# A change to a kernel

A Trainium2 kernel in Tile for eight cores. Each change is traced through the code before it is run; then its result is given, and at the end why.

## The inputs

From the reference program:

~~~python
D_MODEL = 1024
BATCH = 1
SEQ = 2048
DEPTH = 1
N_MIXERS = 4
BLOCK = 128
EPS = 1e-6
SB_HEADS = 16
SB_HEAD_DIM = D_MODEL // SB_HEADS
SB_WIDTH = SB_HEADS * SB_HEAD_DIM
GM_WIDTH = 2 * D_MODEL
GM_CHUNK = 128
GM_GROUPS = 16
CV_WIDTH = 2 * D_MODEL
CV_KERNEL = 31
FX_HEADS = 16
FX_HEAD_DIM = D_MODEL // FX_HEADS
FX_WIDTH = FX_HEADS * FX_HEAD_DIM
kernel_name = "hybrid_sb_gmlp_conv_fox_trunk"
_drawn_inputs = setup_float32
def setup_float32(seed: int = 0) -> dict:
    key = jax.random.key(0)
    ks = iter(jax.random.split(key, 32))
    nA, nB, nC, nD = _layer_counts()
    f32 = jnp.float32
    def nrm(shape, scale):
        return jax.random.normal(next(ks), shape, f32) * scale
    def gain(n, width):
        return 1.0 + nrm((n, width), 0.02)
    d_in = D_MODEL ** -0.5
    return {
        "x": nrm((BATCH, SEQ, D_MODEL), 1.0),
        "a_norm": gain(nA, D_MODEL),
        "a_w_in": nrm((nA, D_MODEL, 4 * SB_WIDTH), d_in),
        "a_w_out": nrm((nA, SB_WIDTH, D_MODEL), SB_WIDTH ** -0.5),
        "b_norm": gain(nB, D_MODEL),
        "b_w_in": nrm((nB, D_MODEL, 3 * GM_WIDTH), d_in),
        "b_v_ln_g": gain(nB, GM_WIDTH),
        "b_v_ln_b": nrm((nB, GM_WIDTH), 0.02),
        "b_w_s": nrm((nB, GM_GROUPS, GM_CHUNK, GM_CHUNK), GM_CHUNK ** -0.5),
        "b_b_s": 1.0 + nrm((nB, GM_GROUPS, GM_CHUNK), 0.1),
        "b_w_out": nrm((nB, GM_WIDTH, D_MODEL), GM_WIDTH ** -0.5),
        "c_norm": gain(nC, D_MODEL),
        "c_w_in": nrm((nC, D_MODEL, 3 * CV_WIDTH), d_in),
        "c_conv_w": nrm((nC, CV_KERNEL, CV_WIDTH), CV_KERNEL ** -0.5),
        "c_conv_b": nrm((nC, CV_WIDTH), 0.02),
        "c_ln_g": gain(nC, CV_WIDTH),
        "c_ln_b": nrm((nC, CV_WIDTH), 0.02),
        "c_w_out": nrm((nC, CV_WIDTH, D_MODEL), CV_WIDTH ** -0.5),
        "d_norm": gain(nD, D_MODEL),
        "d_w_in": nrm((nD, D_MODEL, 4 * FX_WIDTH + FX_HEADS), d_in),
        "d_b_f": 3.0 + nrm((nD, FX_HEADS), 0.5),
        "d_w_out": nrm((nD, FX_WIDTH, D_MODEL), FX_WIDTH ** -0.5),
        "final_norm": 1.0 + nrm((D_MODEL,), 0.02),
    }
def setup_float32(seed=0):
    import zlib
    import numpy as np
    out = dict(_drawn_inputs(seed))
    spreads = {}
    factors = {'a_norm': 4.658, 'final_norm': 2.825}
    for name, (base, spread) in spreads.items():
        noise = np.random.default_rng([zlib.crc32(name.encode()), seed]).standard_normal(out[name].shape)
        drawn = base * np.exp(spread * noise) if base else spread * noise
        out[name] = __import__('jax').numpy.asarray(drawn.astype(out[name].dtype))
    for name, factor in factors.items():
        out[name] = (out[name] * factor).astype(out[name].dtype)
    return out
def setup_inputs():
    return {k: jnp.asarray(v).astype(jnp.bfloat16) for k, v in setup_float32(0).items()}
~~~

## The kernel

This version passes the check below.

~~~python
from contextlib import ExitStack
from concourse import mybir
import concourse.bass as bass
from concourse.masks import make_identity
BF = mybir.dt.bfloat16
F32 = mybir.dt.float32
I32 = mybir.dt.int32
ACT = mybir.ActivationFunctionType
ALU = mybir.AluOpType
AX = mybir.AxisListType
ENG = mybir.EngineType
GR = [list(range(8))]
NC = 4
UNITS = [(0, 0, 512), (1, 0, 512), (2, 0, 512), (3, 0, 256), (3, 256, 256)]
NU = len(UNITS)
NEG = -1.0e30
TSTICK = 32.0
def input_shard_spec():
    return {}
def kernel(tc, ins, outs):
    nc = tc.nc
    out = outs[0]
    x, a_norm, w_in, w_out, fnorm = ins["x"], ins["a_norm"], ins["a_w_in"], ins["a_w_out"], ins["final_norm"]
    pid = nc.sync.partition_id()
    with ExitStack() as es:
        cst = es.enter_context(tc.sbuf_pool(name="cst", bufs=1))
        wk = es.enter_context(tc.sbuf_pool(name="wk", bufs=2))
        psZ = es.enter_context(tc.psum_pool(name="psZ", bufs=1))
        psP = es.enter_context(tc.psum_pool(name="psP", bufs=3))
        psO = es.enter_context(tc.psum_pool(name="psO", bufs=1))
        psM = es.enter_context(tc.psum_pool(name="psM", bufs=2))
        def T(shape, dt, name):
            return cst.tile(shape, dt, name=name)
        x0 = [T([128, 1024], BF, f"x0{t}") for t in range(4)]
        for t in range(4):
            nc.sync.dma_start(out=x0[t][:], in_=x[0, 128 * t:128 * t + 128, :])
        an = T([8, 128], BF, "an")
        nc.scalar.dma_start(out=an[:], in_=a_norm[0, :].rearrange("(k p) -> k p", p=128))
        wt = {}
        for nm in "qkvg":
            wt[nm] = T([128, 8, 128], BF, "w" + nm)
        def load_w(nm):
            s = "qkvg".index(nm)
            nc.sync.dma_start(out=wt[nm][:], in_=w_in[0, :, bass.ds(pid * 128 + 1024 * s, 128)]
                              .rearrange("(k p) m -> p k m", p=128))
        xt = [T([128, 1024], BF, "xt0"), T([64, 1024], BF, "xt1")]
        def load_xt(c):
            p, a = (c - 1) // 2, (c - 1) % 2
            nc.sync.dma_start(out=xt[p][64 * a:64 * a + 64, :], in_=x[0, bass.ds(pid * 64 + 512 * c, 64), :])
        load_w("q")
        load_xt(1)
        load_xt(2)
        load_w("k")
        load_w("g")
        load_w("v")
        load_xt(3)
        fold = [1024 // n for c, o, n in UNITS]
        xr = [T([128, 1024 // H], BF, f"xr{u}") for u, H in enumerate(fold)]
        for u, (c, o, n) in enumerate(UNITS):
            M, W = 128 // fold[u], 1024 // fold[u]
            for h in range(fold[u]):
                nc.sync.dma_start(out=xr[u][M * h:M * h + M, :],
                                  in_=x[0, bass.ds(pid * M + 512 * c + o, M), W * h:W * h + W])
        wo = T([128, 8, 1024], BF, "wo")
        fn = {H: T([128, 1024 // H], BF, f"fn{H}") for H in sorted(set(fold))}
        def late_loads():
            for k in range(0, 8, 4):
                nc.scalar.dma_start(out=wo[:, k:k + 4, :], in_=w_out[0, 128 * k:128 * k + 512, :].rearrange("(k p) d -> p k d", p=128))
            for H, t in fn.items():
                m, w = 128 // H, 1024 // H
                for h in range(H):
                    nc.scalar.dma_start(out=t[m * h:m * h + m, :], in_=fnorm[w * h:w * h + w].partition_broadcast(m))
        ident = T([128, 128], BF, "ident")
        make_identity(nc, ident[:])
        cst_half = T([128, 1], F32, "mhalf")
        nc.vector.memset(cst_half[:], -0.5)
        mask = T([128, 4, 64], BF, "mask")
        nc.vector.memset(mask[:], 0.0)
        for a in range(2):
            nc.gpsimd.affine_select(out=mask[64 * a:64 * a + 64], in_=mask[64 * a:64 * a + 64], pattern=[[0, 4], [1, 64]],
                                    compare_op=ALU.is_gt, fill=NEG, base=0, channel_multiplier=-1)
        negm = T([128, 64], BF, "negm")
        nc.vector.memset(negm[:], NEG)
        tri = [T([128, 128], BF, f"tri{a}") for a in range(2)]
        for a in range(2):
            nc.vector.memset(tri[a][:], -1.0)
            nc.gpsimd.affine_select(out=tri[a][:], in_=tri[a][:], pattern=[[-1, 128]], compare_op=ALU.is_gt,
                                    fill=0.0, base=0, channel_multiplier=1)
        nc.vector.memset(tri[0][64:128, 0:64], 0.0)
        nc.vector.memset(tri[0][0:64, 64:128], -1.0)
        nones = T([128, 128], BF, "nones")
        nc.vector.memset(nones[:], -1.0)
        fsum = {H: T([128, 128], F32, f"fsum{H}") for H in sorted(set(fold))}
        def fold_sums():
            for H, t in fsum.items():
                nc.gpsimd.memset(t[:], 0.0)
                for i in range(-H + 1, H):
                    nc.gpsimd.affine_select(out=t[:], in_=t[:], pattern=[[-1, 128]], compare_op=ALU.not_equal,
                                            fill=1.0, base=i * (128 // H), channel_multiplier=1)
        wrm = T([128, 512], BF, "wrm")
        nc.vector.memset(wrm[:], 1.0)
        xT = [None] + [T([128, 8, 8, 64], BF, f"xT{c}") for c in range(1, 4)]
        oall = [T([128, 8, n // 8], BF, f"oall{u}") for u, (c, o, n) in enumerate(UNITS)]
        big = [T([128, 8, 1024 // H], BF, f"big{u}") for u, H in enumerate(fold)]
        cc = es.enter_context(tc.collective(replica_groups=GR, sems=3 + 2 * NU,
                                            shared_outs=[t[:] for t in xT[1:] + oall + big]))
        sems = list(cc.sems)
        def exchange(dst, src, **pat):
            r = sems.pop()
            n = cc.remote_dma_broadcast_einops(dst, src, remote_sem=r, **pat)
            cc.wait_inc(r, n, acquire=[dst])
        def rstd_of(ss, name, n=128, w=1):
            r = wk.tile([128, w], F32, name=name + "_ms")
            nc.gpsimd.tensor_scalar(out=r[0:n], in0=ss, scalar1=1.0 / 1024, scalar2=1e-6, op0=ALU.mult, op1=ALU.add)
            q = wk.tile([128, w], F32, name=name + "_rs")
            nc.gpsimd.tensor_tensor(out=q[0:n], in0=r[0:n], in1=cst_half[0:n].to_broadcast([n, w]), op=ALU.pow)
            return q
        gcol = T([128, 8, 1], BF, "gcol")
        gcolf = T([128, 8], F32, "gcolf")
        def gain_columns():
            gps_ = psM.tile([128, 8], BF, name="gps", tag="m")
            nc.tensor.transpose(gps_[:], an[:], ident[0:8, 0:8])
            nc.vector.tensor_copy(gcol[:, :, 0], gps_[:])
            nc.vector.tensor_copy(gcolf[:], gps_[:])
        st = [dict() for _ in range(NC)]
        un = [dict() for _ in range(NU)]
        xT0 = [T([128, 4, 512], BF, f"xT0{i}") for i in range(2)]
        ss0 = T([128, 4], F32, "ss0")
        rb0 = T([128, 512], F32, "rb0")
        def warmup(n):
            W = psO.tile([128, 512], F32, name="W", tag="O")
            for _ in range(n):
                nc.tensor.matmul(W[:], lhsT=wrm[:, 0:128], rhs=wrm[:], start=True, stop=True)
        ps0 = {}
        def square0(t):
            junk = wk.tile([128, 1024], BF, name="junk")
            nc.scalar.activation(out=junk[:], in_=x0[t][:], func=ACT.Square, accum_out=ss0[:, t:t + 1])
        def start0(t):
            if t < 3:
                tp = psP.tile([128, 8, 128], BF, name="tp", tag="pp")
                tps = [tp[:, 0:4, :], tp[:, 4:8, :]]
            else:
                tps = [psZ.tile([128, 4, 128], BF, name=f"tpz{i}", tag=f"Z{i}")[:] for i in range(2)]
            for k in range(8):
                nc.tensor.transpose(tps[k // 4][:, k % 4, :], x0[t][:, 128 * k:128 * k + 128], ident[:])
            cs = slice(128 * t, 128 * t + 128)
            for i in range(2):
                if t == 3 and i == 1:
                    for k in range(4):
                        nc.scalar.activation(out=xT0[1][:, k, cs], in_=tps[1][:, k, :], func=ACT.Copy, scale=gcolf[:, 4 + k:5 + k])
                else:
                    nc.vector.tensor_tensor(out=xT0[i][:, :, cs], in0=tps[i],
                                            in1=gcol[:, 4 * i:4 * i + 4].to_broadcast([128, 4, 128]), op=ALU.mult)
        def proj0(nm, t):
            cs = slice(128 * t, 128 * t + 128)
            if nm not in ps0:
                ps0[nm] = psM.tile([128, 512], F32, name="ps0" + nm, tag="m")
                st[0]["ps" + nm] = ps0[nm]
            for k in range(8):
                nc.tensor.matmul(ps0[nm][:, cs], lhsT=wt[nm][:, k, :], rhs=xT0[k // 4][:, k % 4, cs], start=(k == 0), stop=(k == 7),
                                 skip_group_check=True)
        rs0 = [None]
        def rstd0():
            rs = rstd_of(ss0[:], "n0", w=4)
            rs0[0] = rs
            hi = wk.tile([128, 4], BF, name="rshi", bufs=1)
            lo = wk.tile([128, 4], BF, name="rslo", bufs=1)
            nc.vector.tensor_copy(hi[:], rs[:])
            nc.vector.tensor_tensor(out=lo[:], in0=rs[:], in1=hi[:], op=ALU.subtract)
            rb = psP.tile([128, 512], F32, name="rb", tag="pp")
            for t in range(4):
                for i, part in enumerate((hi, lo)):
                    nc.tensor.matmul(rb[:, 128 * t:128 * t + 128], lhsT=part[:, t:t + 1].to_broadcast([128, 128]), rhs=ident[:],
                                     start=(i == 0), stop=(i == 1), skip_group_check=True)
            rs0.append(rb)
        n1 = [dict() for _ in range(2)]
        def s1_square(p):
            n = xt[p].shape[0]
            junk = wk.tile([128, 1024], BF, name="junk")
            ss = wk.tile([128, 1], F32, name="ss")
            nc.scalar.activation(out=junk[0:n], in_=xt[p][:], func=ACT.Square, accum_out=ss[0:n])
            n1[p]["rs"] = rstd_of(ss[0:n], "n1", n)
        def s1_scale(p):
            n = xt[p].shape[0]
            xn = wk.tile([128, 1024], BF, name="xn")
            nc.vector.tensor_scalar(out=xn[0:n], in0=xt[p][:], scalar1=n1[p]["rs"][0:n], scalar2=None, op0=ALU.mult)
            n1[p]["xn"] = xn
        def s1_transpose(p):
            n = xt[p].shape[0]
            tp = psP.tile([128, 8, n], BF, name="tp", tag="pp")
            for k in range(8):
                nc.tensor.transpose(tp[:, k, :], n1[p]["xn"][0:n, 128 * k:128 * k + 128], ident[0:n, 0:n])
            n1[p]["tp"] = tp
        def s1_send(c):
            p, a = (c - 1) // 2, (c - 1) % 2
            src = T([128, 8, 64], BF, f"ags{c}")
            nc.vector.tensor_tensor(out=src[:], in0=n1[p]["tp"][:, :, 64 * a:64 * a + 64],
                                    in1=gcol[:].to_broadcast([128, 8, 64]), op=ALU.mult)
            exchange(xT[c][:], src[:], repeat="R p k t -> S p R k t")
        def xcols(c, k):
            return xT0[k // 4][:, k % 4, :] if c == 0 else xT[c][:, :, k, :]
        flg = T([128, NC * 8], F32, "flg")
        def qk_proj(c, nm):
                s = st[c]
                ps = psP.tile([128, 512], F32, name="pp" + nm, tag="pp")
                for k in range(8):
                    nc.tensor.matmul(ps[:], lhsT=wt[nm][:, k, :], rhs=xcols(c, k), start=(k == 0), stop=(k == 7))
                s["ps" + nm] = ps
                evac(c, nm)
        def evac(c, nm):
                s = st[c]
                ps = s["ps" + nm]
                sb = T([128, 512], BF, f"{nm}T{c}")
                if c == 0:
                    nc.vector.scalar_tensor_tensor(out=sb[:], in0=ps[:], scalar=0.125 if nm == "q" else 1.0, in1=rb0[:],
                                                   op0=ALU.mult, op1=ALU.mult)
                elif nm == "q":
                    nc.vector.tensor_scalar(out=sb[:], in0=ps[:], scalar1=0.125, scalar2=None, op0=ALU.mult)
                else:
                    nc.scalar.activation(out=sb[:], in_=ps[:], func=ACT.Copy)
                s[nm] = sb
        def v_proj(c):
            s = st[c]
            ps = psP.tile([128, 4, 128], F32, name="ppv", tag="pp")
            for b in range(4):
                for k in range(8):
                    if c == 0:
                        nc.tensor.matmul(ps[:, b, :], lhsT=xT0[k // 4][:, k % 4, 128 * b:128 * b + 128], rhs=wt["v"][:, k, :],
                                         start=(k == 0), stop=(k == 7))
                    else:
                        for a in range(2):
                            nc.tensor.matmul(ps[64 * a:64 * a + 64, b, :], lhsT=xT[c][:, 2 * b + a, k, :], rhs=wt["v"][:, k, :],
                                             start=(k == 0), stop=(k == 7), skip_group_check=True)
            sb = T([128, 4, 128], BF, f"v{c}")
            if c == 0:
                for b in range(4):
                    nc.vector.tensor_scalar(out=sb[:, b], in0=ps[:, b], scalar1=rs0[0][:, b:b + 1], scalar2=0.5,
                                            op0=ALU.mult, op1=ALU.mult)
            else:
                nc.scalar.activation(out=sb[:], in_=ps[:], func=ACT.Copy, scale=0.5)
            s["v"] = sb
            vb = T([128, 4, 128], BF, f"vb{c}")
            nc.vector.tensor_copy(vb[0:64], sb[0:64])
            nc.vector.tensor_copy(vb[64:128, 1:4], sb[64:128, 0:3])
            if c == 0:
                nc.vector.memset(vb[64:128, 0], 0.0)
            else:
                nc.vector.tensor_copy(vb[64:128, 0], st[c - 1]["v"][64:128, 3])
            s["vb"] = vb
        def g_proj(c):
            s = st[c]
            ps = psP.tile([128, 512], F32, name="ppg", tag="pp")
            for k in range(8):
                nc.tensor.matmul(ps[:], lhsT=wt["g"][:, k, :], rhs=xcols(c, k), start=(k == 0), stop=(k == 7))
            s["gps"] = ps
            if c == 0:
                gs = wk.tile([128, 512], F32, name="gs", bufs=1)
                nc.vector.tensor_tensor(out=gs[:], in0=ps[:], in1=rb0[:], op=ALU.mult)
                s["gps"] = gs
        def g_gate(c):
            s = st[c]
            th = wk.tile([128, 512], F32, name="th")
            nc.scalar.activation(out=th[:], in_=s["gps"][:], func=ACT.Tanh, scale=0.5)
            sg = T([128, 512], F32, f"sg{c}")
            nc.vector.scalar_tensor_tensor(out=sg[:], in0=th[:], scalar=1.0, in1=s["gps"][:], op0=ALU.add, op1=ALU.mult)
            s["sg"] = sg
        def par(ap, a):
            return ap.rearrange("p (b a t) -> p a b t", a=2, t=64)[:, a]
        def scores(c):
            o, n = 0, 512
            s = m = st[c]
            Z = [psZ.tile([128, 512], F32, name=f"Z{h}", tag=f"Z{h}") for h in range(2)]
            m["Z"] = Z
            hs = [slice(0, 64), slice(64, 128)]
            q, k = s["q"], s["k"]
            seen = set()
            js = list(range(o // 64, (o + n) // 64)) + [o // 64 - 1]
            for j in js:
                a = j % 2
                lo, hi = max(64 * j, o), min(64 * j + 128, o + n)
                for h in range(2):
                    if j >= 0:
                        lhsT, rhs = k[hs[h], 64 * j:64 * j + 64], q[hs[h], lo:hi]
                    elif c > 0:
                        lhsT, rhs = st[c - 1]["k"][hs[h], 448:512], q[hs[h], lo:hi]
                    else:
                        lhsT, rhs = ident[hs[h], hs[h]], negm[hs[h], :]
                    nc.tensor.matmul(Z[h][64 * a:64 * a + 64, lo - o:hi - o], lhsT=lhsT, rhs=rhs,
                                     start=(h, a) not in seen, stop=False, skip_group_check=True)
                    seen.add((h, a))
            for a in range(2):
                for h in range(2):
                    nc.tensor.matmul(par(Z[h][64 * a:64 * a + 64, 0:n], a), lhsT=ident[hs[h], hs[h]], rhs=mask[hs[h], 0:n // 128],
                                     start=False, stop=False, skip_group_check=True)
            m["sp"], m["sb"] = [], []
            for h in range(2):
                sp = wk.tile([128, 512], F32, name=f"sp{h}")
                nc.scalar.activation(out=sp[:, 0:n], in_=Z[h][:, 0:n], func=ACT.Softplus)
                sb = wk.tile([128, 512], BF, name=f"sb{h}")
                nc.vector.tensor_copy(sb[:, 0:n], sp[:, 0:n])
                m["sp"].append(sp)
                m["sb"].append(sb)
        def tris(c):
            o, n = 0, 512
            m = st[c]
            m["w"] = []
            for h in range(2):
                for a in range(2):
                    nc.tensor.matmul(par(m["Z"][h][:, 0:n], a), lhsT=tri[a][:], rhs=par(m["sb"][h][:, 0:n], a),
                                     start=False, stop=True, skip_group_check=True)
            F = psM.tile([128, 8], F32, name="F", tag="m")
            for h in range(2):
                for b in range(n // 128):
                    nc.tensor.matmul(F[:, n // 128 * h + b:n // 128 * h + b + 1], lhsT=m["sb"][h][:, 128 * b:128 * b + 128],
                                     rhs=nones[:, 0:1], start=True, stop=True, skip_group_check=True)
            for h in range(2):
                lw = wk.tile([128, 512], F32, name=f"lw{h}")
                nc.vector.tensor_tensor(out=lw[:, 0:n], in0=m["Z"][h][:, 0:n], in1=m["sp"][h][:, 0:n], op=ALU.subtract)
                w = wk.tile([128, 512], BF, name=f"w{h}")
                nc.scalar.activation(out=w[:, 0:n], in_=lw[:, 0:n], func=ACT.Exp)
                m["w"].append(w)
            f0 = c * 8 + o // 64
            nc.vector.tensor_copy(flg[:, f0:f0 + n // 64], F[:, 0:n // 64])
        def av(c):
            s = st[c]
            O = psO.tile([128, 512], F32, name="O")
            for u, (uc, o, n) in enumerate(UNITS):
                if uc != c:
                    continue
                for j in range(o // 64, (o + n) // 64):
                    for h in range(2):
                        hs = slice(64 * h, 64 * h + 64)
                        cs = slice(64 * j, 64 * j + 64)
                        vv = s["v"] if j % 2 else s["vb"]
                        nc.tensor.matmul(O[hs, cs], lhsT=vv[:, j // 2, hs], rhs=s["w"][h][:, cs], start=True, stop=True,
                                         skip_group_check=True)
                og = T([128, n], BF, f"og{u}")
                nc.vector.tensor_tensor(out=og[:], in0=O[:, o:o + n], in1=s["sg"][:, o:o + n], op=ALU.mult)
                exchange(oall[u][:], og[:], rearrange="R p (S f) -> S p R f")
        def outp(u):
            m, H = un[u], fold[u]
            M, W = 128 // H, 1024 // H
            Y = psM.tile([128, W], F32, name="Y", tag="m")
            for k in range(8):
                for h in range(H):
                    nc.tensor.matmul(Y[M * h:M * h + M, :], lhsT=oall[u][:, k, :], rhs=wo[:, k, W * h:W * h + W],
                                     start=(k == 0), stop=(k == 7), skip_group_check=True, tile_position=(0, M * h))
            r = wk.tile([128, W], F32, name="r")
            nc.vector.tensor_tensor(out=r[:], in0=Y[:], in1=xr[u][:], op=ALU.add)
            junk = wk.tile([128, W], BF, name="junk2")
            ss = wk.tile([128, 1], F32, name="ss2")
            nc.scalar.activation(out=junk[:], in_=r[:], func=ACT.Square, accum_out=ss[:])
            m["r"], m["ss"] = r, ss
        def fin(u):
            c, o, n = UNITS[u]
            m, H = un[u], fold[u]
            W = 1024 // H
            pr = psM.tile([128, 1], F32, name="pr", tag="m")
            nc.tensor.matmul(pr[:], lhsT=fsum[H][:], rhs=m["ss"][:], start=True, stop=True)
            ms = wk.tile([128, 1], F32, name="ss3")
            nc.vector.tensor_copy(ms[:], pr[:])
            rs = rstd_of(ms[:], "n2")
            y = T([128, W], BF, f"y{u}")
            nc.vector.scalar_tensor_tensor(out=y[:], in0=m["r"][:], scalar=rs[:], in1=fn[H][:], op0=ALU.mult, op1=ALU.mult)
            exchange(big[u][:], y[:], repeat="R p f -> S p R f")
            t0 = 512 * c + o
            for h in range(H):
                M = 128 // H
                nc.sync.dma_start(out=out[0, t0:t0 + n, :].rearrange("(r t) (a f) -> a t r f", r=8, a=H)[h],
                                  in_=big[u][M * h:M * h + M])
        with tc.manual_schedule(engines={ENG.PE, ENG.Activation, ENG.Pool, ENG.DVE}):
            warmup(5)
            gain_columns()
            for t in range(4):
                square0(t)
            start0(0)
            warmup(1)
            start0(1)
            start0(2)
            warmup(1)
            start0(3)
            for t in range(4):
                proj0("q", t)
            proj0("k", 0)
            rstd0()
            proj0("k", 1)
            s1_square(0)
            s1_scale(0)
            proj0("k", 2)
            s1_transpose(0)
            s1_send(1)
            proj0("k", 3)
            nc.vector.tensor_copy(rb0[:], rs0[1][:])
            evac(0, "q")
            evac(0, "k")
            s1_send(2)
            s1_square(1)
            g_proj(0)
            scores(0)
            g_gate(0)
            late_loads()
            v_proj(0)
            fold_sums()
            tris(0)
            s1_scale(1)
            s1_transpose(1)
            s1_send(3)
            for c in range(1, 4):
                qk_proj(c, "q")
                if c > 1:
                    fin(c - 2)
                qk_proj(c, "k")
                av(c - 1)
                if c < 3:
                    g_proj(c)
                    scores(c)
                    g_gate(c)
                    v_proj(c)
                    outp(c - 1)
                    tris(c)
            scores(3)
            g_proj(3)
            g_gate(3)
            tris(3)
            v_proj(3)
            outp(2)
            av(3)
            fin(2)
            outp(3)
            fin(3)
            outp(4)
            fin(4)
~~~

## The check

Each version is built for the chip and then run in the instruction-level simulator with its race detector on. The run must end, and the outputs must be finite and agree with the reference within bounds. A version can fail by a data race, a semaphore race, a deadlock, NaN or inf, wrong values, a read of memory that it has not written, or a refusal by the build. The simulator fills memory that was never written with NaN and refuses most reads of bytes that still belong to an earlier tile. Tile gives a tile its slot at its first write; tiles of one tag take their slots in the order in which the code first writes them, while other ready work may be reordered; a deadlock over slots is found when the kernel is built.

## Change 1, to the kernel above

~~~diff
--- before.py
+++ after.py
@@ -96,7 +96,7 @@
                 nc.gpsimd.memset(t[:], 0.0)
                 for i in range(-H + 1, H):
                     nc.gpsimd.affine_select(out=t[:], in_=t[:], pattern=[[-1, 128]], compare_op=ALU.not_equal,
-                                            fill=1.0, base=i * (128 // H), channel_multiplier=1)
+                                            fill=1.0 / 1024, base=i * (128 // H), channel_multiplier=1)
         wrm = T([128, 512], BF, "wrm")
         nc.vector.memset(wrm[:], 1.0)
         xT = [None] + [T([128, 8, 8, 64], BF, f"xT{c}") for c in range(1, 4)]
@@ -261,8 +261,11 @@
             s = st[c]
             th = wk.tile([128, 512], F32, name="th")
             nc.scalar.activation(out=th[:], in_=s["gps"][:], func=ACT.Tanh, scale=0.5)
+            s["th"] = th
+        def g_mul(c):
+            s = st[c]
             sg = T([128, 512], F32, f"sg{c}")
-            nc.vector.scalar_tensor_tensor(out=sg[:], in0=th[:], scalar=1.0, in1=s["gps"][:], op0=ALU.add, op1=ALU.mult)
+            nc.vector.scalar_tensor_tensor(out=sg[:], in0=s["th"][:], scalar=1.0, in1=s["gps"][:], op0=ALU.add, op1=ALU.mult)
             s["sg"] = sg
         def par(ap, a):
             return ap.rearrange("p (b a t) -> p a b t", a=2, t=64)[:, a]
@@ -357,9 +360,10 @@
             W = 1024 // H
             pr = psM.tile([128, 1], F32, name="pr", tag="m")
             nc.tensor.matmul(pr[:], lhsT=fsum[H][:], rhs=m["ss"][:], start=True, stop=True)
-            ms = wk.tile([128, 1], F32, name="ss3")
-            nc.vector.tensor_copy(ms[:], pr[:])
-            rs = rstd_of(ms[:], "n2")
+            ms = wk.tile([128, 1], F32, name="n2_ms")
+            nc.vector.tensor_scalar(out=ms[:], in0=pr[:], scalar1=1e-6, scalar2=None, op0=ALU.add)
+            rs = wk.tile([128, 1], F32, name="n2_rs")
+            nc.gpsimd.tensor_tensor(out=rs[:], in0=ms[:], in1=cst_half[:], op=ALU.pow)
             y = T([128, W], BF, f"y{u}")
             nc.vector.scalar_tensor_tensor(out=y[:], in0=m["r"][:], scalar=rs[:], in1=fn[H][:], op0=ALU.mult, op1=ALU.mult)
             exchange(big[u][:], y[:], repeat="R p f -> S p R f")
@@ -381,14 +385,14 @@
             start0(3)
             for t in range(4):
                 proj0("q", t)
+            rstd0()
             proj0("k", 0)
-            rstd0()
-            proj0("k", 1)
             s1_square(0)
             s1_scale(0)
-            proj0("k", 2)
             s1_transpose(0)
             s1_send(1)
+            proj0("k", 1)
+            proj0("k", 2)
             proj0("k", 3)
             nc.vector.tensor_copy(rb0[:], rs0[1][:])
             evac(0, "q")
@@ -398,19 +402,21 @@
             g_proj(0)
             scores(0)
             g_gate(0)
+            s1_scale(1)
             late_loads()
             v_proj(0)
             fold_sums()
             tris(0)
-            s1_scale(1)
-            s1_transpose(1)
-            s1_send(3)
+            g_mul(0)
             for c in range(1, 4):
                 qk_proj(c, "q")
+                if c == 1:
+                    s1_transpose(1)
+                    s1_send(3)
+                qk_proj(c, "k")
+                av(c - 1)
                 if c > 1:
                     fin(c - 2)
-                qk_proj(c, "k")
-                av(c - 1)
                 if c < 3:
                     g_proj(c)
                     scores(c)
@@ -418,14 +424,16 @@
                     v_proj(c)
                     outp(c - 1)
                     tris(c)
+                    g_mul(c)
             scores(3)
             g_proj(3)
             g_gate(3)
+            outp(2)
             tris(3)
+            g_mul(3)
             v_proj(3)
-            outp(2)
+            fin(2)
             av(3)
-            fin(2)
             outp(3)
             fin(3)
             outp(4)
~~~

### Trace

1. Hunks in order.
 - `fold_sums`: the fill becomes `1.0 / 1024` in the F32 tiles `fsum2` and `fsum4`.
 - `g_gate` is split. The Tanh keeps its place and stores `s["th"]`; the new `g_mul` does the product into `sg{c}`. This touches tag `th` (2 slots) and the `pp` bank of `gps`.
 - `fin`: the copy and `rstd_of` give way to a DVE add of 1e-6 out of `pr` and a Pool `pow`. Tags are `n2_ms` and `n2_rs`; `ss3` goes.
 - Opening schedule: `rstd0` moves ahead of `proj0("k", 0)`, and `s1_square(0)` to `s1_send(1)` move ahead of k trips 1 to 3. Tags `pp` and `m`.
 - `s1_scale(1)` moves before `v_proj(0)`. `s1_transpose(1)` and `s1_send(3)` move behind `qk_proj(1, "q")`. `fin(c - 2)` moves behind `av(c - 1)`, and `g_mul(0)` and `g_mul(c)` follow their `tris`.
 - Tail: `outp(2)` moves before `tris(3)`, `g_mul(3)` after it, and `fin(2)` before `av(3)`.

2. Scale of the sums. Does the division by 1024 happen exactly once? `rstd_of` multiplied by `1.0 / 1024` and then added 1e-6. Now `pr = fsum.T @ ss` carries 1/1024 and the DVE adds `scalar1=1e-6`. `fin` no longer calls `rstd_of`, and `fsum` has no other reader. For H=2 the bases are -64, 0, 64; for H=4 they run from -96 to 96 in steps of 32. Each select keeps the earlier entries and fills one diagonal. 1/1024 is a power of two, exact in F32. The mean square is unchanged and counted once.

3. Operands of the new `fin`. The DVE reads one tensor, `pr`, from PSUM and writes SBUF, which the Trainium skill's PSUM page permits. Pool then reads `ms` and `cst_half`, both [128,1] F32 in SBUF; the same page bars Pool only from PSUM, and `pr` is not its operand. `cst_half[:]` has the shape that `to_broadcast([128, 1])` produced. `cst_half` is memset to -0.5 during setup. `rs[:]` is then a full [128,1] scalar for `y`. Nothing is read unwritten.

4. `pp` slots at the opening (3 banks). Writers in order: tp(0), tp(1), tp(2) of `start0`, then `rb`, then tp of `s1_transpose(0)`, then g0.
 - `rb` needs the first tp, released by the DVE multiplies of `start0(0)`, which precede it in code.
 - The s1 tp needs the second, released by `start0(1)`.
 - g0 needs the third, released by `start0(2)`.
 - v0 needs `rb`, whose last reader `nc.vector.tensor_copy(rb0[:], rs0[1][:])` comes before `g_proj(0)`.
 No first write precedes its release in program order.

5. `rstd0` sooner: are its inputs written? `ss0` columns 0..3 come from the four `square0` calls at the start. Pool makes `rs`, the DVE makes `hi` and `lo`, and PE uses them with `ident`. PE waits there, but the ACT squares depend only on the x0 loads, and nothing they need sits behind `rstd0` on PE. `rs0.append(rb)` still precedes `rs0[1]`.

6. `m` slots at the opening (2 banks): gps, ps0q, ps0k. `ps0k` takes the gps bank, released by the two copies in `gain_columns`. Do the interleaved s1 transposes disturb the ps0k groups? They write the `pp` bank. Inside ps0k each column group t finishes its eight matmuls before t+1 opens, so the `start` that clears has_written bits over the bank (PSUM page) meets no open sum. The k groups still all precede `evac(0, "k")`.

7. s1 for pair 1. `s1_square(1)` runs before `g_proj(0)` and sets `n1[1]["rs"]`; `s1_scale(1)` then reads it and writes the second `xn` of 2 slots. `s1_transpose(1)` reads `n1[1]["xn"]` later. `n1_rs` has 2 slots and two writes. `pp` writers become g0, v0, q1, tp1, k1, g1, v1.
 - q1 takes the s1 tp(0) bank, read last by `s1_send(2)`.
 - tp1 takes g0's, released by the `gs` multiply, since `s["gps"] = gs` moves the gate to SBUF.
 - k1 takes v0's, evacuated by the DVE in `v_proj(0)`.
 - g1 takes q1's, evacuated by the DVE in `evac`.
 - v1 takes tp1's, read by `s1_send(3)`.
 All of these releases are earlier in the code.

8. Does delaying `s1_send(3)` behind a wait on a remote arrival make a circle between cores? `qk_proj(1, "q")` needs `xT[1]`, sent by every core in `s1_send(1)`, which does not need `xT[3]`. The first reader of `xT[3]` is `qk_proj(3, "q")`, two trips later. The send precedes it on every core, so no circle forms. The bodies of `wait_inc` and the broadcast are left out.

9. `g_mul` holds `gps` longer. Trip c=1: g1 is held through `scores(1)`, `v_proj(1)`, `outp(0)` and `tris(1)`; only v1 is written in `pp` meanwhile. q2 follows and takes k1's bank, which ACT evacuated. k2 takes v1's, which ACT evacuated in `v_proj(1)`, and g2 takes g1's; `g_mul(1)` comes before `g_proj(2)`. Trip c=2 has the same sequence without tp1: q2, k2, g2, v2, then `g_mul(2)`, then q3, k3. Tail: g3 and v3 are two tiles, with `g_mul(3)` between them on the DVE; v3 does not need g3's bank because q3 or k3 is already evacuated. `th` has one live tile at a time against 2 slots; `gs` with `bufs=1` is written only once.

10. Is `sg` written before `av`? `av(0)` follows `g_mul(0)`; `av(1)` and `av(2)` follow `g_mul` of the previous trip; `av(3)` follows `g_mul(3)`. The name `st[c]["sg"]` is set each time before use.

11. `m` tag through the loop: F0, Y0, F1, pr0, Y1, F2, pr1, Y2, F3, pr2, then Y3, pr3, Y4, pr4. Each needs the release two places back: F3 needs pr1, read by the DVE add in `fin(1)`; pr2 needs Y2, read by the add into `r`; Y3 needs F3, copied into `flg` in `tris(3)`. All these reads precede in code. `outp(2)` waits for `oall[2]`, sent by `av(2)` in trip 3, before it.

12. `wk` tiles around `fin`. `r` and `ss2`: outp(0), fin(0), outp(1), fin(1), outp(2), fin(2) alternate, so at most one is live and two slots suffice. `w`: av(c-1) reads `w` before `tris(c)` rewrites the tag. `n2_ms` and `n2_rs` are read by the next instructions only.

13. Semaphores. `sems.pop()` runs 3 times for xT, 5 for oall and 5 for big: 13, which is 3 + 2*5. Moving `fin` after `av` changes which semaphore serves which exchange, identically on all cores since the program does not branch on pid. Each semaphore serves one exchange, and each dst and src buffer is written once, so no increment meets a foreign wait. On trip 2, `av(1)`'s exchange now precedes `fin(0)`'s and neither reads the other's data.

14. `late_loads` and `fold_sums` come after `s1_scale(1)` but before their readers: `wo` first in `outp(0)`, `fn` and `fsum` first in `fin(0)`. SBUF loses the tiny `ss3` and gains nothing.

15. Weighing. Steps 2 to 14 leave no fault that the printed lines support. The riskiest new access is the DVE read of `s["gps"]` in `g_mul(c)`, held in a `pp` bank across `v_proj`; for c = 1 and 2 it closes because `g_mul(c)` stands before `g_proj(c + 1)`, the first writer that needs that bank. What remains uncertain is the unseen collective code under the new order of exchanges. The forecast is that the version passes.

Verdict before the run: it passes the check (chance of passing: 90 in 100).

### Result

The version passed the check.

## Why change 1 passed

A near version was refused by the build:

~~~text
ValueError: I-826 (InstTensorTensor): ins[0], tensor 'pr_822', is in PSUM, which the Pool engine (nc.gpsimd) cannot read or write, and the compiler refuses it. Issue this instruction on nc.vector or nc.scalar, or give it a tensor in SBUF
~~~

From that version to this one:

~~~diff
--- before.py
+++ after.py
@@ -98,8 +98,4 @@
                     nc.gpsimd.affine_select(out=t[:], in_=t[:], pattern=[[-1, 128]], compare_op=ALU.not_equal,
                                             fill=1.0 / 1024, base=i * (128 // H), channel_multiplier=1)
-        orow = T([1, 128], F32, "orow")
-        nc.vector.memset(orow[:], 1.0)
-        erow = T([1, 1], F32, "erow")
-        nc.vector.memset(erow[:], 1e-6)
         wrm = T([128, 512], BF, "wrm")
         nc.vector.memset(wrm[:], 1.0)
@@ -364,8 +360,9 @@
             W = 1024 // H
             pr = psM.tile([128, 1], F32, name="pr", tag="m")
-            nc.tensor.matmul(pr[:], lhsT=orow[:], rhs=erow[:], start=True, stop=False)
-            nc.tensor.matmul(pr[:], lhsT=fsum[H][:], rhs=m["ss"][:], start=False, stop=True)
+            nc.tensor.matmul(pr[:], lhsT=fsum[H][:], rhs=m["ss"][:], start=True, stop=True)
+            ms = wk.tile([128, 1], F32, name="n2_ms")
+            nc.vector.tensor_scalar(out=ms[:], in0=pr[:], scalar1=1e-6, scalar2=None, op0=ALU.add)
             rs = wk.tile([128, 1], F32, name="n2_rs")
-            nc.gpsimd.tensor_tensor(out=rs[:], in0=pr[:], in1=cst_half[:], op=ALU.pow)
+            nc.gpsimd.tensor_tensor(out=rs[:], in0=ms[:], in1=cst_half[:], op=ALU.pow)
             y = T([128, W], BF, f"y{u}")
             nc.vector.scalar_tensor_tensor(out=y[:], in0=m["r"][:], scalar=rs[:], in1=fn[H][:], op0=ALU.mult, op1=ALU.mult)
~~~

The easiest place to break was the new `fin`. The sum `pr` is written by the PE into a PSUM tile of tag `m`, and the power runs on Pool.

In the near version `nc.gpsimd.tensor_tensor(out=rs[:], in0=pr[:], in1=cst_half[:], op=ALU.pow)` took `pr` directly. The build refused it: `ins[0], tensor 'pr_822', is in PSUM, which the Pool engine (nc.gpsimd) cannot read or write`. The rule is in the message, and the Trainium skill's PSUM page states it too: GpSimd cannot touch PSUM.

The passing version puts `nc.vector.tensor_scalar(out=ms[:], in0=pr[:], scalar1=1e-6, scalar2=None, op0=ALU.add)` between them. The DVE reads `pr`, the 1e-6 enters there instead of by the near version's extra matmul of `orow` and `erow`, and Pool reads only `ms` and `cst_half` in SBUF.

The value holds because `fill=1.0 / 1024` supplies the division that `rstd_of` made before, once and exactly.

The moved blocks keep each bank's last read ahead of its next first write. For c = 1 and 2, `g_mul(c)` reads `s["gps"]` before the third-next `pp` tile after v, the next g projection, needs that bank. For c = 0 `s["gps"]` is the SBUF tile `gs`, and after g3 only v3 is written in `pp`.

The trace in hindsight. The forecast was right. Step 3 decided it: `pr` is not Pool's operand.

Step 9 is loose in one place, not false. "v3 does not need g3's bank because q3 or k3 is already evacuated" names two candidates; the order q3, k3, g3, v3 over three banks gives v3 the bank of q3. Also "with `g_mul(3)` between them on the DVE" holds in code order.

Step 14 says SBUF "gains nothing" after losing `ss3`; `n2_ms` and `n2_rs` were already tags through `rstd_of`, so that holds.

Step 8 left the body of `wait_inc` open. As called here, `cc.wait_inc` only declares that its semaphore will gain a count and holds no engine; this core's later reads and writes of `xT[3]`, the buffer in `acquire=`, wait for the cores' `s1_send(3)`. The pass settles that doubt and step 15's for the simulator; the chip was not run.

To carry over. When a helper that ran on Pool is inlined so that a matmul sum feeds it, check each Pool operand's memory: a PSUM sum must first pass through VectorE or ScalarE into SBUF. Check also that a constant folded into the matmul weights is applied once.
